# A change to a kernel

A Trainium2 kernel in raw Bass. Each change is traced through the code before it is run; then its result is given, and at the end why.

## The inputs

From the reference program:

~~~python
D_MODEL = 1024
BATCH = 1
SEQ = 2048
DEPTH = 1
DEC_BATCH = 1
DEC_SEQ = 64
PAST_LEN = 1024
CHUNK = 64
A_HEADS = 6
A_HEAD_DIM = 64
A_WIDTH = A_HEADS * A_HEAD_DIM
A_PAST_CHUNKS = 8
A_PAST_ROWS = A_PAST_CHUNKS * CHUNK
A_BAND = A_PAST_ROWS + CHUNK
A_REL_MIN = -(CHUNK - 1)
A_REL_MAX = 128
A_REL_SIZE = A_REL_MAX - A_REL_MIN + 1
ATT_SCALE = A_HEAD_DIM ** -0.5
B_HEADS = 6
B_HEAD_DIM = 64
B_WIDTH = B_HEADS * B_HEAD_DIM
B_GROUPS = 2
B_HPG = B_HEADS // B_GROUPS
B_STATE = 128
B_CONV = 4
B_CONV_DIM = B_WIDTH + 2 * B_GROUPS * B_STATE
SSD_CHUNK = 128
C_GROUPS = 4
C_GROUP_DIM = 64
C_WIDTH = C_GROUPS * C_GROUP_DIM
C_CHUNK = 128
D_MIX = A_WIDTH + B_WIDTH + C_WIDTH
IN_SIZES = (A_WIDTH, A_WIDTH, A_WIDTH, B_WIDTH, B_CONV_DIM, B_HEADS, C_WIDTH, C_WIDTH)
N_IN = 3 * A_WIDTH + B_WIDTH + B_CONV_DIM + B_HEADS + 2 * C_WIDTH
D_FF = 2816
FFN_CONV = 3
DN_ALPHA = (2 * DEPTH) ** 0.25
DN_BETA = (8 * DEPTH) ** -0.25
LN_EPS = 1e-5
RMS_EPS = 1e-5
~~~

The reference program's inputs, by name, type and shape:

~~~text
x_prompt: float32 [1, 2048, 1024]
x_sample: float32 [1, 64, 1024]
cache_attn_k: float32 [1, 1, 512, 6, 64]
cache_attn_v: float32 [1, 1, 512, 6, 64]
state_ssm: float32 [1, 1, 6, 64, 128]
state_ssm_conv: float32 [1, 1, 3, 896]
state_ffn_conv: float32 [1, 1, 2, 5632]
ln_in_g: float32 [1024]
ln_in_b: float32 [1024]
w_in: float32 [1, 1024, 2950]
attn_rel_bias: float32 [1, 6, 192]
ssm_conv_w: float32 [1, 4, 896]
ssm_conv_b: float32 [1, 896]
ssm_dt_bias: float32 [1, 6]
ssm_a_log: float32 [1, 6]
ssm_d: float32 [1, 6]
gmlp_w: float32 [1, 4, 128, 128]
gmlp_b: float32 [1, 4, 128]
mix_norm_g: float32 [1, 1024]
w_out: float32 [1, 1024, 1024]
ln1_g: float32 [1, 1024]
ln1_b: float32 [1, 1024]
ffn_w_in: float32 [1, 1024, 5632]
ffn_conv_w: float32 [1, 3, 5632]
ffn_conv_b: float32 [1, 5632]
ffn_w_out: float32 [1, 2816, 1024]
ln2_g: float32 [1, 1024]
ln2_b: float32 [1, 1024]
~~~

## The kernel

This version passes the check below. Parts that the changes do not touch are left out, as marked.

~~~python
from contextlib import ExitStack
import concourse.bass as bass
from concourse import mybir
F32 = mybir.dt.float32
F32R = mybir.dt.float32r
ALU = mybir.AluOpType
ACT = mybir.ActivationFunctionType
P = 128
D = 1024
KD = D // P
SEQ = 2048
NSMP = 64
ROWS = SEQ + NSMP
NT = SEQ // P
CACHE = 512
HEADS = 6
HD = 64
AW = HEADS * HD
STATE = 128
XBC = AW + 4 * STATE
NXBC = XBC // P
CW = 256
CG = 4
DFF = 2816
# ... lines 25 to 27 left out
MASKED = -1e30
REL = 192
WIN = CACHE + P
# ... lines 31 to 44 left out
class Place:
    def __init__(self, nc, ctx, stage):
        self.nc, self.ctx, self.stage = nc, ctx, stage
    def sb(self, name, shape, dt=F32):
        return self.ctx.enter_context(self.nc.sbuf_tensor(f"{self.stage}_{name}", shape, dt))
    def here(self):
        return -(-self.nc.sbuf_base // 32) * 32
    def over(self, name, at, shape, dt=F32):
        return self.nc.alloc_sbuf_tensor_at(f"{self.stage}_{name}", shape, dt, offset=at)
    def ps(self, name, shape):
        return self.ctx.enter_context(self.nc.psum_tensor(f"{self.stage}_{name}", shape, F32))
    def sem(self, name):
        return self.nc.alloc_semaphore(f"{self.stage}_{name}")
# ... lines 58 to 63 left out
def make_identity(pool, ident, zero_done, ident_done):
    pool.memset(ident[:], 0.0).then_inc(zero_done, 1)
    pool.wait_ge(zero_done, 1)
    pool.affine_select(out=ident[:], in_=ident[:], compare_op=ALU.not_equal, fill=1.0, base=0,
                       pattern=[[-1, P]], channel_multiplier=1).then_inc(ident_done, 1)
def project_rows(nc, d):
    with nc.cleanup_on_exit(), ExitStack() as ctx:
        m = Place(nc, ctx, "pr")
        cols = [(V0, 512), (V0 + 512, 256), (G0, CW), (DT0, HEADS + CW)]
        at = [0, 512, 768, 1024]
# ... lines 74 to 86 left out
        zero_done, ident_done = m.sem("zero_done"), m.sem("ident_done")
# ... lines 88 to 109 left out
        with nc.Block() as block:
            @block.sync
            def _(sp):
# ... lines 113 to 119 left out
                def step(t, p, i):
# ... lines 121 to 129 left out
                    sp.dma_start(d["v_rows"][tile_rows(t), :], v_out[:n, p, :]).then_inc(y_stored[p], 16)
# ... lines 131 to 134 left out
                    sp.dma_start(d["uv_rows"][tile_rows(t), :], uv_out[:n, p, :]).then_inc(y_stored[p], 16)
# ... lines 136 to 257 left out
            def _(pe):
                pe.wait_ge(ident_done, 1)
# ... lines 260 to 267 left out
                def step(t, p, i):
# ... lines 269 to 275 left out
                    outs = [(ps_y[:n, p, b, 0:w], 512 * b, w) for b, w in enumerate((512, 512, HEADS + CW))]
# ... lines 277 to 293 left out
def project_features(nc, d):
    NC_ = NT + 1
    d["sbuf_base"] = nc.sbuf_base
    steps = {name: nc.alloc_sbuf_tensor(f"dt_{name}", [P, NC_, HEADS], F32) for name in ("dt", "dta", "ncum", "ecum", "dts", "etot")}
    d["steps"] = steps
    with nc.cleanup_on_exit(), ExitStack() as ctx:
        m = Place(nc, ctx, "pf")
        GN = 304
        NG = ROWS // GN
        TAIL = SEQ - NG * GN
        NM = (2 * AW + XBC) // P
# ... lines 305 to 316 stand in the diff
        qk_hi, qk_lo = m.sb("qk_hi", [P, 2, GN], F32R), m.sb("qk_lo", [P, 2, GN], F32R)
        cin = m.sb("cin", [P, 2, 3 + GN])
        conv, conv_out = m.sb("conv", [P, 2, GN]), m.sb("conv_out", [P, 2, GN])
        NV = 8 * NXBC
        ident, vec_rows, vecs = m.sb("ident", [P, P]), m.sb("vec_rows", [NV, P]), m.sb("vecs", [P, 8, NXBC])
        taps, shift, halo_smp = vecs[:, 0:4], vecs[:, 4], vecs[:, 5:8]
        halo = m.sb("halo", [P, 3, NXBC])
        ext = m.sb("ext", [HEADS, WIN + P])
        d["bias_rows"] = nc.dram_tensor("pf_bias_rows", (HEADS, P, WIN), F32, kind="Internal").ap()
# ... lines 326 to 328 left out
        zero_done, ident_done = m.sem("zero_done"), m.sem("ident_done")
        vec_loaded, vec_turned, vec_done, halo_zeroed = m.sem("vec_loaded"), m.sem("vec_turned"), m.sem("vec_done"), m.sem("halo_zeroed")
        states_turned, states_done = m.sem("states_turned"), m.sem("states_done")
        dt_loaded, const_done = m.sem("dt_loaded"), m.sem("const_done")
# ... lines 333 to 335 left out
        first_xt_loaded = [m.sem("first_xt_loaded0"), m.sem("first_xt_loaded1")]
        xt_hi_done, xt_lo_done = m.sem("xt_hi_done"), m.sem("xt_lo_done")
        y_done, evac_done, qk_lo_done = m.sem("y_done"), m.sem("evac_done"), m.sem("qk_lo_done")
        halo_in_done, conv_done, tap_done, silu_done = m.sem("halo_in_done"), m.sem("conv_done"), m.sem("tap_done"), m.sem("silu_done")
# ... lines 340 to 346 stand in the diff
            if isinstance(g, int):
                return slice(g * GN, g * GN + width(g))
            return bass.ds(g * GN, GN)
        def groups(eng, step, then=None):
# ... lines 351 to 354 left out
            with eng.Fori(1, NG // 2) as i:
                step(2 * i, 0, i)
                step(2 * i + 1, 1, i)
            step(NG, 0, NG // 2)
        def half_features(e):
            return slice(e * KD // 2, (e + 1) * KD // 2)
        def scale(j):
            return HD ** -0.5 if j < NQK // 2 else 1.0
        def tail(g):
            return isinstance(g, int) and g == NG
        def xbc_count(g, j):
            return (NXBC + 1 - j % 2) // 2 * g + j // 2
        with nc.Block() as block:
            @block.sync
            def _(sp):
                for k in range(KD):
# ... lines 371 to 376 left out
                    rows = slice(k * P, (k + 1) * P)
                    sp.dma_start(w_raw[:, k % 4, 0:2 * AW], d["w_in"][rows, 0:2 * AW]).then_inc(w_loaded[k % 4], 16)
                    sp.dma_start(w_raw[:, k % 4, 2 * AW:], d["w_in"][rows, X0:X0 + XBC]).then_inc(w_loaded[k % 4], 16)
                def step(g, p, i):
                    n = width(g)
                    for j in range(NQK):
                        sp.wait_ge(qk_lo_done, NQK * g + j + 1)
                        alone(sp)
                        rows = slice(j * P, (j + 1) * P)
                        sp.dma_start(d["qk_hi"][rows, gcols(g)], qk_hi[:, j % 2, :n].bitcast(F32)).then_inc(qk_stored[j % 2], 16)
                        sp.dma_start(d["qk_lo"][rows, gcols(g)], qk_lo[:, j % 2, :n].bitcast(F32)).then_inc(qk_stored[j % 2], 16)
                    for j in range(NXBC):
                        sp.wait_ge(silu_done, NXBC * g + j + 1)
# ... lines 390 to 393 left out
                sp.dma_start(d["prompt_ssm_conv"].rearrange("c (m p) -> (c m) p", p=P), states_t[:, 0, :]).then_inc(state_stored, 16)
                sp.dma_start(d["sample_ssm_conv"].rearrange("c (m p) -> (c m) p", p=P), states_t[:, 1, :]).then_inc(state_stored, 16)
                sp.wait_ge(state_stored, 32)
                for p in range(2):
                    sp.wait_ge(qk_stored[p], 32 * (NQK // 2) * (NG + 1))
                    sp.wait_ge(xbc_stored[p], 16 * xbc_count(NG + 1, p))
            @block.gpsimd
            def _(pool):
# ... lines 402 to 404 left out
                pool.dma_start(vec_rows[0:4 * NXBC, :], d["ssm_conv_w"].rearrange("c (m p) -> (c m) p", p=P)).then_inc(vec_loaded, 16)
                pool.dma_start(vec_rows[4 * NXBC:5 * NXBC, :], d["ssm_conv_b"].rearrange("(m p) -> m p", p=P)).then_inc(vec_loaded, 16)
                pool.dma_start(vec_rows[5 * NXBC:, :], d["state_ssm_conv"].rearrange("c (m p) -> (c m) p", p=P)).then_inc(vec_loaded, 16)
                make_identity(pool, ident, zero_done, ident_done)
                pool.dma_start(dt[:, 0:NT, :], d["dt_rows"][0:SEQ, :].rearrange("(t p) h -> p t h", p=P)).then_inc(dt_loaded, 16)
                pool.dma_start(dt[:NSMP, NT, :], d["dt_rows"][SEQ:ROWS, :]).then_inc(dt_loaded, 16)
                pool.dma_start(dt_bias[:], bc_row(d["ssm_dt_bias"], HEADS)).then_inc(dt_loaded, 16)
                pool.dma_start(a_row[:], bc_row(d["ssm_a_log"], HEADS)).then_inc(dt_loaded, 16)
# ... lines 413 to 416 left out
                pool.dma_start(ext[:, WIN - P - 1:WIN - P - 1 + REL], back, allow_slow_non_contiguous=True).then_inc(table_loaded, 16)
                pool.wait_ge(table_loaded, 16)
                lo, hi = WIN - P - 1, WIN - P - 1 + REL
                pool.tensor_copy(ext[:, 0:lo], ext[:, lo:lo + 1].to_broadcast([HEADS, lo]))
                pool.tensor_copy(ext[:, hi:], ext[:, hi - 1:hi].to_broadcast([HEADS, WIN + P - hi])).then_inc(ext_done, 1)
                pool.wait_ge(ext_done, 1)
                pool.dma_start(d["rel_ext"], ext[:]).then_inc(ext_stored, 16)
                pool.wait_ge(ext_stored, 16)
                by_query = bass.AP(d["rel_ext"].tensor, P - 1, [[WIN + P, HEADS], [-1, P], [1, WIN]])
                pool.dma_start(d["bias_rows"], by_query).then_inc(bias_stored, 16)
                def step(g, p, i):
                    if not isinstance(g, int) or g + 2 <= NG:
# ... lines 429 to 431 left out
                pool.wait_ge(w_lo_done, KD)
                pool.memset(ones[:], 1.0).then_inc(zero_done, 1)
                pool.wait_ge(zero_done, 2)
                pool.affine_select(out=upper[:], in_=ones[:], compare_op=ALU.is_ge, fill=0.0, base=0,
# ... lines 436 to 446 stand in the diff
                    act.wait_ge(w_loaded[k % 4], 32 * (k // 4 + 1))
                    act.copy(w_hi[:, k, :], w_raw[:, k % 4, :]).then_inc(w_hi_done, 1)
                    if k in (0, 3):
                        ks = half_features(k // 3)
                        act.wait_ge(first_xt_loaded[k // 3], 16)
                        act.copy(xt_hi[:, 0, ks, :], xt[:, 0, ks, :]).then_inc(xt_hi_done, 1)
                def split_hi(g, p, i):
                    n = width(g)
                    act.wait_ge(xt_loaded[p], 16 * (i + p))
                    wait_if(act, y_done, NM * (g - 1))
                    act.copy(xt_hi[:, p, :, :n], xt[:, p, :, :n]).then_inc(xt_hi_done, 1)
                def step(g, p, i):
                    n = width(g)
                    for j in range(NQK):
                        if not (isinstance(g, int) and g == 0 and j < 2):
                            act.wait_ge(qk_stored[j % 2], 32 * (NQK // 2 * g + j // 2))
                        act.wait_ge(y_done, NM * g + j + 1)
                        act.mul(qk_hi[:, j % 2, :n], ps_y[:, j, :n], scale(j)).then_inc(evac_done, 1)
                    if not tail(g):
                        split_hi(g + 1, 1 - p, i + p)
                    def silu(j):
                        if not (isinstance(g, int) and g == 0 and j < 2):
                            act.wait_ge(xbc_stored[j % 2], 16 * xbc_count(g, j))
                        act.wait_ge(conv_done, NXBC * g + j + 1)
# ... lines 471 to 475 left out
                    for j in range(NXBC):
                        wait_if(act, conv_done, NXBC * g + j - (1 if j != 0 else 0) if j != 1 else NXBC * g)
                        act.wait_ge(y_done, NM * g + NQK + j + 1)
                        y = ps_y[:, (NQK + j) % 8, :n]
                        if tail(g):
                            act.copy(cin[:, j % 2, 3:3 + TAIL], y[:, :TAIL])
                            act.copy(cin[:, j % 2, TAIL + 6:n + 6], y[:, TAIL:]).then_inc(evac_done, 1)
                        else:
                            act.copy(cin[:, j % 2, 3:3 + n], y).then_inc(evac_done, 1)
                        if j >= 1:
                            silu(j - 1)
                    silu(NXBC - 1)
                def exponents():
                    act.wait_ge(dt_loaded, 64)
                    act.activation(a_row[:], a_row[:], ACT.Exp).then_inc(exp_done, 1)
                    act.wait_ge(chain_done, 3)
                    act.activation(ex[:], ex[:], ACT.Exp).then_inc(exp_done, 1)
# ... lines 493 to 496 left out
                act.activation(den[:], num[:], ACT.Exp).then_inc(exp_done, 1)
                act.wait_ge(states_turned, 1)
                for e in range(2):
                    act.copy(states_t[:, e, :], ps_y[0:3 * NXBC, 7, e * P:(e + 1) * P]).then_inc(states_done, 1)
            @block.vector
            def _(dve):
# ... lines 503 to 521 left out
                def step(g, p, i):
                    n = width(g)
                    for j in range(NQK):
                        if not (isinstance(g, int) and g == 0 and j < 2):
                            dve.wait_ge(qk_stored[j % 2], 32 * (NQK // 2 * g + j // 2))
                        dve.wait_ge(evac_done, NM * g + j + 1)
# ... lines 528 to 533 left out
                    for j in range(NXBC):
# ... lines 535 to 538 left out
                        dve.wait_ge(evac_done, NM * g + NQK + j + 1)
# ... lines 540 to 557 left out
                        dve.scalar_tensor_tensor(out=y, in0=c[:, 3:3 + nc_], scalar=taps[:, 3, j:j + 1], in1=y,
                                                 op0=ALU.mult, op1=ALU.add).then_inc(conv_done, 1)
# ... lines 560 to 564 left out
                def time_steps():
# ... lines 566 to 582 left out
                    link(dve.tensor_scalar(a_row[:], a_row[:], -1.0, None, ALU.mult))
                    link(dve.tensor_tensor(dta[:], dt[:], a_row[:].unsqueeze(1).to_broadcast([P, NC_, HEADS]), ALU.mult))
# ... lines 585 to 587 left out
                dve.tensor_scalar(ncum[:], ps_y[:, 6, 0:NC_ * HEADS].rearrange("p (t h) -> p t h", h=HEADS), -1.0, None,
                                  ALU.mult).then_inc(ncum_done, 1)
                dve.wait_ge(ncum_done, 1)
                dve.tensor_tensor(num[:], ncum[:], ps_y[:, 6, P:P + NC_ * HEADS].rearrange("p (t h) -> p t h", h=HEADS),
                                  ALU.add).then_inc(ncum_done, 1)
                dve.wait_ge(exp_done, 3)
                dve.tensor_tensor(dts[:], dt[:], den[:], ALU.mult).then_inc(decay_done, 1)
                dve.wait_ge(decay_done, 1)
            @block.tensor
            def _(pe):
                pe.wait_ge(ident_done, 1)
                pe.wait_ge(vec_loaded, 48)
                pe.transpose(ps_y[:, 7, 0:NV], vec_rows[:], ident[0:NV, 0:NV]).then_inc(vec_turned, 1)
                def step(g, p, i):
# ... lines 602 to 604 left out
                    def product(j, k):
                        c = slice(j * P, (j + 1) * P)
# ... lines 607 to 620 left out
                    for j in range(8 if first else 0, NM):
                        wait_if(pe, evac_done, NM * g + j - 4)
                        if j == NQK - 1:
                            wait_if(pe, qk_lo_done, NQK * g)
                        if j >= 8:
                            pe.wait_ge(qk_lo_done, NQK * g + j - 7)
# ... lines 627 to 638 stand in the diff
class Band:
    def __init__(self, t):
        self.t = t
        self.smp = isinstance(t, int) and t == NT
        self.nb = min(t + 1, 5) if isinstance(t, int) else 5
        self.nq = NSMP if self.smp else P
        self.width = CACHE + NSMP if self.smp else self.nb * P
        self.col0 = 0 if self.smp else WIN - self.width
    def block_rows(self, k):
        return min(P, self.width - k * P)
    def first(self):
        return self.t + 1 - self.nb
    def block(self, k):
        return (k if k < CACHE // P else NT) if self.smp else self.first() + k
    def key_cols(self, c, n):
        if self.smp:
            return slice(c, c + n) if c < CACHE else slice(SEQ + c - CACHE, SEQ + c - CACHE + n)
        at = self.first() * P + c
        return slice(at, at + n) if isinstance(at, int) else bass.ds(at, n)
# ... lines 658 to 667 stand in the diff
        top, ntop, total, inv = (m.sb("top", [P, HEADS]), m.sb("ntop", [P, HEADS]), m.sb("total", [P, HEADS]), m.sb("inv", [P, HEADS]))
        o = m.sb("o", [P, 2, AW])
        k_rows = m.sb("k_rows", [P, 5, AW])
        ps_s, ps_t, ps_o = m.ps("ps_s", [P, 2, 1024]), m.ps("ps_t", [P, 1024]), m.ps("ps_o", [P, 2, 512])
# ... lines 672 to 681 stand in the diff
        rest_turned, rest_done = m.sem("rest_turned"), m.sem("rest_done")
        pv_done, inv_done, o_done = m.sem("pv_done"), m.sem("inv_done"), m.sem("o_done")
        o_stored = [m.sem("o_stored0"), m.sem("o_stored1")]
        rows_turned, rows_done, rows_stored = m.sem("rows_turned"), m.sem("rows_done"), m.sem("rows_stored")
        caches_stored = m.sem("caches_stored")
        LOOP0, LOOP1 = 6, 14
        def tiles(eng, step, before_last=None):
            def straight(t):
                step(Band(t - 1) if t else None, Band(t), Band(t + 1) if t < NT else None, t % 2)
            for t in range(LOOP0):
                straight(t)
            with eng.Fori(LOOP0 // 2, LOOP1 // 2) as i:
                for p in range(2):
                    t = 2 * i + p
                    step(Band(t - 1), Band(t), Band(t + 1), p)
# ... lines 697 to 700 left out
        def heads(eng, step, before_last=None):
            def tile_step(before, cur, after, p):
                for h in range(HEADS):
                    prev = (cur, p, h - 1) if h else (before, 1 - p, HEADS - 1) if before else None
                    nxt, nxt2 = [(cur, p, x) if x < HEADS else (after, 1 - p, x - HEADS) if after else None
                                 for x in (h + 1, h + 2)]
                    step(prev, (cur, p, h), nxt, nxt2)
            tiles(eng, tile_step, before_last)
        def tile_count(b, p, each, ahead=0):
            return each * (b.t // 2 + ahead) if isinstance(b.t, int) else each // 2 * (b.t - p) + each * ahead
        by_head = {name: d[name].rearrange("(h f) c -> f h c", f=HD) for name in ("qk_hi", "qk_lo")}
        def load_queries(eng, b, p):
            done = smp_loaded if b.smp else loaded[p]
            cols = tile_rows(b.t)
# ... lines 715 to 723 stand in the diff
                for at in (0, HD):
                    eng.dma_start(k_part[at:at + HD, :, cols].bitcast(F32), by_head[part][:, HEADS:, cols]).then_inc(done, 16)
        with nc.Block() as block:
            @block.sync
            def _(sp):
                def load(b, p):
# ... lines 730 to 737 stand in the diff
                def load_cache_v():
                    sp.wait_ge(pv_done, HEADS * 8)
                    sp.dma_start(v[:, 0:4, :], d["cache_v"].rearrange("(b p) w -> p b w", p=P)).then_inc(smp_loaded, 16)
                tiles(sp, step, load_cache_v)
                sp.wait_ge(rows_done, 5)
                sp.dma_start(d["prompt_k"].rearrange("(b p) w -> p b w", p=P), k_rows[:, 0:4, :]).then_inc(rows_stored, 16)
                sp.dma_start(d["sample_k"], k_rows[:NSMP, 4, :]).then_inc(rows_stored, 16)
                sp.wait_ge(rows_stored, 32)
# ... lines 746 to 762 stand in the diff
                    pool.dma_start(d["mixed"][tile_rows(b.t), 0:AW], o[:b.nq, p, :]).then_inc(o_stored[p], 16)
# ... lines 764 to 769 stand in the diff
                pool.wait_ge(o_stored[1], 16 * 8)
                pool.wait_ge(caches_stored, 48)
            @block.vector
# ... lines 773 to 779 stand in the diff
                    dve.wait_ge(s_done, n + 1)
                    if isinstance(n, int) and n - 3 < NO_REST:
                        wait_if(dve, turned, n - 2)
                    else:
                        dve.wait_ge(rest_turned, n - 2 - NO_REST)
                    alone(dve)
                    dve.tensor_tensor_reduce(out=s[:b.nq, h % 3, :b.width], in0=ps_s[:b.nq, par, :b.width],
                                             in1=bias[:b.nq, h, b.col0:b.col0 + b.width], scale=1.0, scalar=-3e38,
# ... lines 788 to 791 left out
                def normalise(x):
                    b, p, h = x
                    n, par = HEADS * b.t + h, h % 2
                    if h == 0 and not (isinstance(b.t, int) and b.t < 2):
                        dve.wait_ge(o_stored[p], tile_count(b, p, 16))
# ... lines 797 to 799 left out
                    dve.tensor_scalar(o[:b.nq, p, h * HD:(h + 1) * HD], ps_o[:b.nq, par, 0:HD], inv[:b.nq, h:h + 1],
# ... lines 801 to 816 left out
                add_bias((Band(0), 0, 0))
                add_bias((Band(0), 0, 1))
                def step(prev, cur, nxt, nxt2):
                    if nxt2:
                        add_bias(nxt2)
                    take_rest(cur)
                    if prev:
                        normalise(prev)
                def cache_lo():
                    for h in range(HEADS):
                        dve.wait_ge(cache_hi_done, h + 1)
                        dve.tensor_tensor(k_lo[:, h, 0:CACHE], ps_o[:, h % 2, :], k_hi[:, h, 0:CACHE].bitcast(F32),
                                          ALU.subtract).then_inc(cache_lo_done, 1)
                heads(dve, step, cache_lo)
                normalise((Band(NT), 0, HEADS - 1))
# ... lines 832 to 837 left out
            def _(act):
                def exp(x):
# ... lines 840 to 842 left out
                    act.activation(s[:b.nq, h % 3, :b.width], s[:b.nq, h % 3, :b.width], ACT.Exp,
                                   bias=ntop[:b.nq, h:h + 1],
                                   accum_out=total[:b.nq, h:h + 1]).then_inc(exp_done, 1)
                def take_pt(x):
                    b, p, h = x
                    n, par = HEADS * b.t + h, h % 2
                    act.wait_ge(turned, n + 1)
                    wait_if(act, pv_done, n - 1)
                    nf = min(b.nb, NFIRST)
# ... lines 852 to 858 stand in the diff
                        exp(nxt)
                    take_pt(cur)
                def cache_hi():
                    for h in range(HEADS):
                        act.wait_ge(cache_turned, h + 1)
                        act.copy(k_hi[:, h, 0:CACHE], ps_o[:, h % 2, :]).then_inc(cache_hi_done, 1)
                heads(act, step, cache_hi)
            @block.tensor
            def _(pe):
                pe.wait_ge(ident_done, 1)
                def score(x):
                    b, p, h = x
                    n, par = HEADS * b.t + h, h % 2
                    if h == 0:
# ... lines 873 to 879 stand in the diff
                        w = min(512, b.width - c)
                        out = ps_s[:b.nq, par, c:c + w]
                        pe.matmul(out, queries, k_hi[:, h, b.key_cols(c, w)], start=True, stop=False)
                        last = pe.matmul(out, queries, k_lo[:, h, b.key_cols(c, w)], start=False, stop=True)
                    last.then_inc(s_done, 1)
                def turn(x):
# ... lines 886 to 889 left out
                    for k in range(b.nb):
                        w = b.block_rows(k)
                        at = k * P if k < NFIRST else REST + (k - NFIRST) * P
# ... lines 893 to 895 left out
                        last = pe.transpose(ps_t[:w, at:at + b.nq], s[:b.nq, h % 3, k * P:k * P + w],
                                            ident[:b.nq, :b.nq])
                    last.then_inc(turned if b.nb <= NFIRST else rest_turned, 1)
                def out(x):
# ... lines 900 to 905 left out
                    for k in range(b.nb):
# ... lines 907 to 909 left out
                        vals = v[:w, blk, h * HD:(h + 1) * HD]
                        if not isinstance(blk, int):
                            vals = vals.rearrange("p a c -> p (a c)")
                        last = pe.matmul(ps_o[:b.nq, par, 0:HD], pt[:w, par, k, :b.nq], vals, start=(k == 0), stop=(k == b.nb - 1))
                    last.then_inc(pv_done, 1)
                score((Band(0), 0, 0))
                score((Band(0), 0, 1))
                def step(prev, cur, nxt, nxt2):
                    if nxt2:
                        score(nxt2)
                    turn(cur)
                    if prev:
                        out(prev)
                def turn_cache():
                    pe.wait_ge(cache_loaded, 16 * 8)
                    pe.wait_ge(o_done, HEADS * LOOP1 - 1)
                    for h in range(HEADS):
                        wait_if(pe, cache_lo_done, h - 1)
                        for k in range(CACHE // P):
                            twice = cache[:, k, h].rearrange("p a f -> p (a f)")
# ... lines 930 to 936 left out
                for b in range(5):
                    n = P if b < 4 else NSMP
                    dst = ps_s[:n, b // 2, (b % 2) * 512:(b % 2) * 512 + AW] if b < 4 else ps_t[:n, 0:AW]
                    cols = slice(SEQ - CACHE + b * P, SEQ - CACHE + b * P + n)
# ... lines 941 to 945 left out
def ssd_and_gmlp(nc, d):
    with nc.cleanup_on_exit(), ExitStack() as ctx:
        m = Place(nc, ctx, "sg")
        NC_ = NT + 1
        ident, upper, ones = m.sb("ident", [P, P]), m.sb("upper", [P, P]), m.sb("ones", [P, P])
# ... lines 951 to 966 left out
        zero_done, ident_done, const_done = m.sem("zero_done"), m.sem("ident_done"), m.sem("const_done")
        small_loaded, wt_turned, wt_done = m.sem("small_loaded"), m.sem("wt_turned"), m.sem("wt_done")
        loaded = [m.sem(f"loaded{b}") for b in range(4)]
# ... lines 970 to 989 left out
        def by_head(a):
            return a.rearrange("p (h c) -> p h c", h=HEADS)
        with nc.Block() as block:
            @block.sync
            def _(sp):
                sp.dma_start(d_row[:], bc_row(d["ssm_d"], HEADS)).then_inc(small_loaded, 16)
                sp.dma_start(ws[:], d["gmlp_w"].rearrange("g i j -> i g j")).then_inc(small_loaded, 16)
                def load(t, b):
                    n = n_rows(t)
                    sp.dma_start(xbc[:, b, :, :n], d["xbc_t"][:, :, tile_rows(t)]).then_inc(loaded[b], 16)
                    sp.dma_start(z[:n, b, :], d["z_rows"][tile_rows(t), :]).then_inc(loaded[b], 16)
                    sp.dma_start(uv[:n, b, :], d["uv_rows"][tile_rows(t), :]).then_inc(loaded[b], 16)
# ... lines 1002 to 1020 left out
            def _(pool):
                make_identity(pool, ident, zero_done, ident_done)
                pool.memset(ones[:], 1.0).then_inc(zero_done, 1)
                pool.wait_ge(zero_done, 2)
                pool.affine_select(out=upper[:], in_=ones[:], compare_op=ALU.is_ge, fill=0.0, base=0,
                                   pattern=[[1, P]], channel_multiplier=-1).then_inc(const_done, 1)
# ... lines 1027 to 1038 left out
                def back(t, b, p, i):
                    n = n_rows(t)
                    pool.wait_ge(state_done, NT + 2 if isinstance(t, int) and t == NT else t + 1)
                    pool.tensor_tensor(by_head(decayed[:]), by_head(state[:]), per_head(etot, t), ALU.mult).then_inc(decayed_done, 1)
# ... lines 1043 to 1081 left out
            def _(dve):
                dve.memset(state[:], 0.0).then_inc(state_done, 1)
                def gmlp_weights():
                    dve.wait_ge(wt_turned, 1)
                    dve.tensor_tensor(wt[:], ps_off[:].rearrange("p (g j) -> p g j", g=CG),
                                      upper[:].unsqueeze(1).to_broadcast([P, CG, P]), ALU.mult).then_inc(wt_done, 1)
# ... lines 1088 to 1093 left out
                def differences(t, p):
# ... lines 1095 to 1104 left out
                    dve.tensor_tensor(cbm[:n, p, :, :n], ps_c[:n, 0:2 * P].rearrange("p (g l) -> p g l", g=2)[:, :, :n],
                                      upper[:n, :n].unsqueeze(1).to_broadcast([n, 2, n]), ALU.mult).then_inc(cbm_done, 1)
# ... lines 1107 to 1121 left out
                def step(t, b, p, i):
# ... lines 1123 to 1130 left out
                    dve.tensor_tensor(by_head(y1[:n, :]), by_head(ps_off[:n, 0:AW]), per_head(ecum, t)[:n], ALU.mult).then_inc(y1_done, 1)
# ... lines 1132 to 1152 left out
            def _(pe):
                pe.wait_ge(const_done, 1)
                pe.wait_ge(ident_done, 1)
# ... lines 1156 to 1159 left out
                def front(t, b, p, i):
                    n = n_rows(t)
                    pe.wait_ge(loaded[b], 48 * (i + 1))
# ... lines 1163 to 1222 left out
def mix_out(nc, d):
    with nc.cleanup_on_exit(), ExitStack() as ctx:
# ... lines 1225 to 1236 left out
        zero_done, ident_done = m.sem("zero_done"), m.sem("ident_done")
# ... lines 1238 to 1257 left out
        def early(t):
# ... lines 1259 to 1261 left out
        with nc.Block() as block:
# ... lines 1263 to 1362 left out
            def _(dve):
                def scale(t, p):
# ... lines 1365 to 1367 left out
                    dve.tensor_scalar(ss[:n, 2:3], ss[:n, 2:3], 1.0 / CW, EPS, ALU.mult, ALU.add).then_inc(ms_done, 1)
# ... lines 1369 to 1427 left out
            def _(pe):
                pe.wait_ge(ident_done, 1)
# ... lines 1430 to 1471 left out
def ffn_up(nc, d):
    with nc.cleanup_on_exit(), ExitStack() as ctx:
# ... lines 1474 to 1478 left out
        WX = 356
        MT = 2 * KF
        NU = NQ * KF
        LASTP = SEQ - 2 * PW - 354
        GAP = H + LASTP
# ... lines 1484 to 1498 left out
        part = m.sb("part", [P, 3, WX])
# ... lines 1500 to 1503 left out
        vec_rows, states_t = c[0:2 * MT, :, 0:P], part[0:2 * MT, 0:2, 0:P]
# ... lines 1505 to 1507 left out
        zero_done, ident_done = m.sem("zero_done"), m.sem("ident_done")
# ... lines 1509 to 1517 left out
        tap0_done, tap1_done, conv_done, gate_done, h_done = (m.sem("tap0_done"), m.sem("tap1_done"), m.sem("conv_done"),
# ... lines 1519 to 1553 left out
        with nc.Block() as block:
            @block.sync
            def _(sp):
                def load_half(j, p, half, done):
                    at = j * P + half * DFF
                    cols = slice(at, at + P) if isinstance(at, int) else bass.ds(at, P)
                    sp.dma_start(w_raw[:, p, half], d["ffn_w_in"][:, cols].rearrange("(k p) c -> p k c", p=P)).then_inc(done, 16)
# ... lines 1561 to 1563 left out
                def x_block(slot, ks, g, q, done):
                    r = PW * q + 352 * g + (2 if g and q == NQ - 1 else 0)
                    if g and q == NQ - 1:
                        sp.dma_start(xb[:, slot, :, 0:GAP], d["x1t"][:, ks, r - H:SEQ]).then_inc(done, 16)
                        sp.dma_start(xb[:, slot, :, SMP:SMP + NSMP], d["x1t"][:, ks, SEQ:ROWS]).then_inc(done, 16)
# ... lines 1569 to 1588 left out
                def store_h(q, j):
# ... lines 1590 to 1597 left out
                    else:
                        sp.dma_start(d["h_t"][:, k, r0 + n:SEQ].rearrange("p a c -> p (a c)"), val1[:, :LASTP]).then_inc(h_stored[1], 16)
                        sp.dma_start(d["h_t"][:, k, SEQ:ROWS].rearrange("p a c -> p (a c)"), val1[:, GAP:GAP + NSMP]).then_inc(h_stored[1], 16)
# ... lines 1601 to 1611 left out
                def load_w(q, j, p, slot):
                    sp.wait_ge(mm_done, 7 * (KF * q + j - 2) + slot + 1)
                    alone(sp)
                    sp.dma_start(w[:, p, slot:slot + 1].bitcast(F32).rearrange("p s h k c -> p s (h k c)"),
                                 split_rows(j, slice(slot, slot + 1))).then_inc(w_loaded[p][slot], 16)
# ... lines 1617 to 1645 left out
                sp.dma_start(d["prompt_ffn_conv"].rearrange("c (m p) -> (c m) p", p=P), states_t[:, 0, :]).then_inc(states_stored, 16)
                sp.dma_start(d["sample_ffn_conv"].rearrange("c (m p) -> (c m) p", p=P), states_t[:, 1, :]).then_inc(states_stored, 16)
# ... lines 1648 to 1682 left out
            def _(act):
# ... lines 1684 to 1709 left out
                def tap0(q, j, which, out, src):
# ... lines 1711 to 1713 left out
                    act.activation(out, src[:, 0:n], ACT.Identity, bias=one(vecs[:, 3, :], mt), scale=one(vecs[:, 0, :], mt)).then_inc(tap0_done, 1)
# ... lines 1715 to 1722 left out
                def silu_c12(q, j):
                    u = KF * q + j
                    n = width(q)
                    act.wait_ge(conv_done, 4 * u + 3)
# ... lines 1727 to 1738 left out
                def body(q, j, p):
# ... lines 1740 to 1772 left out
                    act.wait_ge(conv_done, 4 * u + 1)
# ... lines 1774 to 1796 left out
                def keep_states(src, mt):
                    for e in range(2):
                        at = GAP - 2 + e
# ... lines 1800 to 1807 left out
                act.copy(states_t[:, 0, :], ps_v[0:2 * MT, 0:P]).then_inc(states_done, 1)
                act.copy(states_t[:, 1, :], ps_v[0:2 * MT, P:2 * P]).then_inc(states_done, 1)
            @block.vector
            def _(dve):
# ... lines 1812 to 1844 left out
                def taps(q, j, order, out, src):
# ... lines 1846 to 1852 left out
                    dve.scalar_tensor_tensor(out=out, in0=src[:, 2:2 + n], scalar=one(vecs[:, 2, :], mt), in1=out, op0=ALU.mult,
                                             op1=ALU.add).then_inc(conv_done, 1)
                def products_h(q, j, p):
# ... lines 1856 to 1859 left out
                    dve.wait_ge(conv_done, 4 * u + 4)
# ... lines 1861 to 1943 left out
            def _(pe):
# ... lines 1945 to 1960 left out
                def body(q, j, p):
                    u = KF * q + j
                    wait_if(pe, conv_done, 4 * (u - 2) + 4)
# ... lines 1964 to 1966 left out
                    if is_first(q, j):
                        pe.wait_ge(ident_done, 1)
# ... lines 1969 to 1987 left out
def ffn_down(nc, d):
    with nc.cleanup_on_exit(), ExitStack() as ctx:
# ... lines 1990 to 2035 left out
        with nc.Block() as block:
# ... lines 2037 to 2088 left out
            def _(act):
                def hi(x):
                    act.wait_ge(h_loaded[x.slot], 16 * x.loads)
# ... lines 2092 to 2228 left out
~~~

## The check

Each version is built for the chip and then run in the instruction-level simulator with its race detector on. The run must end, and the outputs must be finite and agree with the reference within bounds. A version can fail by a data race, a semaphore race, a deadlock, NaN or inf, wrong values, a read of memory that it has not written, or a refusal by the build. The simulator fills memory that was never written with NaN and refuses most reads of bytes that still belong to an earlier tile. The race detector takes semaphore waits and drains, with what follows from them, as order. Queue order serves between TensorE's matmuls and transposes, except in the row-tile case below; on another engine it does not order a compute instruction's write after an earlier compute instruction's read, whatever the distance. It also counts as data races, when nothing orders them, two engines on one PSUM bank and 32-partition quadrant, reads included; two matmuls from different row tiles of one tiling mode into one bank and quadrant; and two Pool instructions in which different Q7 cores both read or both write the same 16 partitions, the cores being counted from each operand's start partition. A wait on an engine's compute instruction covers its earlier compute instructions. Most reads of SBUF or PSUM bytes last written under another tensor's name are refused, padding included.

## Change 1, to the kernel above

~~~diff
--- before.py
+++ after.py
@@ -305,12 +305,15 @@
         NQK = 2 * AW // P
         W = 2 * AW + XBC
         dt, dta, ncum, ecum, dts, etot = (steps[name] for name in ("dt", "dta", "ncum", "ecum", "dts", "etot"))
-        dt_bias, a_row = m.sb("dt_bias", [P, HEADS]), m.sb("a_row", [P, HEADS])
         raw_at = m.here()
         w_raw = m.sb("w_raw", [P, 4, W])
-        ex, w2, num, den = (m.over(name, raw_at + 512 * i, [P, NC_, HEADS]) for i, name in enumerate(("ex", "w2", "num", "den")))
-        ones, upper = m.over("ones", raw_at + 2048, [P, P]), m.over("upper", raw_at + 2560, [P, P])
-        states_t = m.over("states_t", raw_at + 3072, [3 * NXBC, 2, P])
+        dt_bias, a_row = m.sb("dt_bias", [P, HEADS]), m.sb("a_row", [P, HEADS])
+        bias = m.over("bias", raw_at, [P, HEADS, WIN])
+        d["bias"], d["bias_at"] = bias, raw_at
+        spare = raw_at + 4 * HEADS * WIN
+        ex, w2, num, den = (m.over(name, spare + 512 * i, [P, NC_, HEADS]) for i, name in enumerate(("ex", "w2", "num", "den")))
+        ones, upper = m.over("ones", spare + 2048, [P, P]), m.over("upper", spare + 2560, [P, P])
+        states_t = m.over("states_t", spare + 3072, [3 * NXBC, 2, P])
         w_hi, w_lo = m.sb("w_hi", [P, KD, W], F32R), m.sb("w_lo", [P, KD, W], F32R)
         xt = m.sb("xt", [P, 2, KD, GN])
         xt_hi, xt_lo = m.sb("xt_hi", [P, 2, KD, GN], F32R), m.sb("xt_lo", [P, 2, KD, GN], F32R)
@@ -340,7 +343,8 @@
         qk_stored = [m.sem("qk_stored0"), m.sem("qk_stored1")]
         xbc_stored = [m.sem("xbc_stored0"), m.sem("xbc_stored1")]
         state_stored = m.sem("state_stored")
-        table_loaded, ext_done, ext_stored, bias_stored = m.sem("table_loaded"), m.sem("ext_done"), m.sem("ext_stored"), m.sem("bias_stored")
+        table_loaded, ext_done, ext_stored = m.sem("table_loaded"), m.sem("ext_done"), m.sem("ext_stored")
+        bias_stored, bias_loaded = m.sem("bias_stored"), m.sem("bias_loaded")
         def width(g):
             return ROWS - NG * GN if isinstance(g, int) and g == NG else GN
         def gcols(g):
@@ -436,11 +440,16 @@
                                    pattern=[[1, P]], channel_multiplier=-1).then_inc(const_done, 1)
                 step(0, 0, 0)
                 step(1, 1, 0)
+                pool.wait_ge(bias_stored, 16)
+                pool.dma_start(bias[:], d["bias_rows"].rearrange("h p c -> p h c")).then_inc(bias_loaded, 16)
                 with pool.Fori(1, NG // 2 - 1) as i:
                     step(2 * i, 0, i)
                     step(2 * i + 1, 1, i)
                 step(NG - 2, 0, NG // 2 - 1)
-                pool.wait_ge(bias_stored, 16)
+                pool.wait_ge(bias_loaded, 16)
+                pool.wait_ge(const_done, 1)
+                pool.memset(bias[0:64, :, WIN - 64:], MASKED)
+                pool.memset(bias[64:P, :, 0:64], MASKED)
             @block.scalar
             def _(act):
                 for k in range(KD):
@@ -627,12 +636,13 @@
                         for k in range(KD):
                             product(j, k)
                 groups(pe, step)
-                pe.wait_ge(conv_done, NXBC * (NG + 1))
+                pe.wait_ge(evac_done, NM * NG + NQK + 1)
                 pe.wait_ge(const_done, 1)
                 pe.wait_ge(dta_all_done, 1)
                 flat = dta[:].rearrange("p t h -> p (t h)")
                 pe.matmul(ps_y[:, 6, 0:NC_ * HEADS], upper[:], flat, start=True, stop=True)
                 pe.matmul(ps_y[:, 6, P:P + NC_ * HEADS], ones[:], flat, start=True, stop=True).then_inc(cum_done, 1)
+                pe.wait_ge(conv_done, NXBC * (NG + 1))
                 for e, rows in enumerate((halo[:].rearrange("p a b -> p (a b)"), halo_smp.rearrange("p a b -> p (a b)"))):
                     last = pe.transpose(ps_y[0:3 * NXBC, 7, e * P:(e + 1) * P], rows, ident[:])
                 last.then_inc(states_turned, 1)
@@ -658,10 +668,11 @@
 def attention(nc, d):
     with nc.cleanup_on_exit(), ExitStack() as ctx:
         m = Place(nc, ctx, "at")
+        assert m.here() == d["bias_at"]
+        bias, bias_place = d["bias"], m.sb("bias_place", [P, HEADS, WIN])
         k_hi, k_lo, v = m.sb("k_hi", [P, HEADS, ROWS], F32R), m.sb("k_lo", [P, HEADS, ROWS], F32R), m.sb("v", [P, NT + 1, AW])
         q, q_smp = m.sb("q", [P, 2, HEADS, P], F32R), m.sb("q_smp", [P, HEADS, NSMP], F32R)
         cache = m.sb("cache", [P, 4, HEADS, 2, HD])
-        bias = m.sb("bias", [P, HEADS, WIN])
         ident, ident_r = m.sb("ident", [P, P]), m.sb("ident_r", [P, HD], F32R)
         s = m.sb("s", [P, 3, WIN])
         pt = m.sb("pt", [P, 2, 5, P])
@@ -672,10 +683,9 @@
         NFIRST, REST = 3, 512
         NO_REST = HEADS * NFIRST
         zero_done, ident_done, ident_r_done = m.sem("zero_done"), m.sem("ident_done"), m.sem("ident_r_done")
-        bias_loaded, bias_done = m.sem("bias_loaded"), m.sem("bias_done")
         cache_loaded, cache_turned, cache_hi_done, cache_lo_done = (
             m.sem("cache_loaded"), m.sem("cache_turned"), m.sem("cache_hi_done"), m.sem("cache_lo_done"))
-        loaded = [m.sem("loaded0"), m.sem("loaded1")]
+        loaded, early_loaded = [m.sem("loaded0"), m.sem("loaded1")], m.sem("early_loaded")
         smp_loaded = m.sem("smp_loaded")
         s_done, biased, ntop_done, exp_done = m.sem("s_done"), m.sem("biased"), m.sem("ntop_done"), m.sem("exp_done")
         turned, pt_done = m.sem("turned"), m.sem("pt_done")
@@ -715,9 +725,19 @@
             for part, at in (("qk_hi", 0), ("qk_lo", HD)):
                 dst = q_smp[at:at + HD, :, :] if b.smp else q[at:at + HD, p, :, :]
                 eng.dma_start(dst.bitcast(F32), by_head[part][:, 0:HEADS, cols]).then_inc(done, 16)
+            if is_early(b):
+                return
             blk = slice(b.t, b.t + 1) if isinstance(b.t, int) else bass.ds(b.t, 1)
             eng.dma_start(v[:b.nq, blk, :], d["v_rows"][cols, :].rearrange("(a p) w -> p a w", a=1)).then_inc(done, 16)
+        EARLY = 4
+        def is_early(b):
+            return isinstance(b.t, int) and 0 < b.t < EARLY
+        def loads(b, p):
+            early = 5 * 16 * len(range(1 + (1 - p), min(b.t + 1, EARLY) if isinstance(b.t, int) else EARLY, 2))
+            return tile_count(b, p, 16 * 7, 1) - early
         def load_keys(eng, b, p):
+            if is_early(b):
+                return
             done = smp_loaded if b.smp else loaded[p]
             cols = tile_rows(b.t)
             for part, k_part in (("qk_hi", k_hi), ("qk_lo", k_lo)):
@@ -730,8 +750,14 @@
                     load_queries(sp, b, p)
                     load_keys(sp, b, p)
                 load_keys(sp, Band(0), 0)
+                load_queries(sp, Band(1), 1)
+                cols = slice(P, EARLY * P)
+                for part, k_part in (("qk_hi", k_hi), ("qk_lo", k_lo)):
+                    for at in (0, HD):
+                        sp.dma_start(k_part[at:at + HD, :, cols].bitcast(F32), by_head[part][:, HEADS:, cols]).then_inc(early_loaded, 16)
+                sp.dma_start(v[:, 1:EARLY, :], d["v_rows"][cols, :].rearrange("(a p) w -> p a w", p=P)).then_inc(early_loaded, 16)
                 def step(before, cur, after, p):
-                    if after is not None:
+                    if after is not None and not (isinstance(after.t, int) and after.t == 1):
                         wait_if(sp, s_done, HEADS * cur.t)
                         alone(sp) if not isinstance(cur.t, int) else None
                         load(after, 1 - p)
@@ -746,17 +772,14 @@
             @block.gpsimd
             def _(pool):
                 make_identity(pool, ident, zero_done, ident_done)
-                pool.wait_ge(ident_done, 1)
-                pool.wait_ge(bias_loaded, 16)
-                pool.memset(bias[0:64, :, WIN - 64:], MASKED)
-                pool.memset(bias[64:P, :, 0:64], MASKED).then_inc(bias_done, 1)
-                for k in range(CACHE // P):
-                    for twice in range(2):
-                        pool.dma_start(cache[:, k, :, twice, :], d["cache_k"][k * P:(k + 1) * P, :].rearrange(
-                            "p (h f) -> p h f", h=HEADS)).then_inc(cache_loaded, 16)
-                pool.dma_start(d["prompt_v"], d["v_rows"][SEQ - 512:SEQ, :]).then_inc(caches_stored, 16)
-                pool.dma_start(d["sample_v"], d["v_rows"][SEQ:ROWS, :]).then_inc(caches_stored, 16)
-                pool.dma_start(d["sample_gmlp_v"], d["uv_rows"][SEQ:ROWS, CW:]).then_inc(caches_stored, 16)
+                def move_caches():
+                    for k in range(CACHE // P):
+                        for twice in range(2):
+                            pool.dma_start(cache[:, k, :, twice, :], d["cache_k"][k * P:(k + 1) * P, :].rearrange(
+                                "p (h f) -> p h f", h=HEADS)).then_inc(cache_loaded, 16)
+                    pool.dma_start(d["prompt_v"], d["v_rows"][SEQ - 512:SEQ, :]).then_inc(caches_stored, 16)
+                    pool.dma_start(d["sample_v"], d["v_rows"][SEQ:ROWS, :]).then_inc(caches_stored, 16)
+                    pool.dma_start(d["sample_gmlp_v"], d["uv_rows"][SEQ:ROWS, CW:]).then_inc(caches_stored, 16)
                 def store_o(b, p):
                     pool.wait_ge(o_done, HEADS * (b.t + 1))
                     alone(pool)
@@ -764,6 +787,8 @@
                 def step(before, cur, after, p):
                     if before is not None:
                         store_o(before, 1 - p)
+                    if isinstance(cur.t, int) and cur.t == LOOP0 - 1:
+                        move_caches()
                 tiles(pool, step)
                 store_o(Band(NT), 0)
                 pool.wait_ge(o_stored[0], 16 * 9)
@@ -773,7 +798,6 @@
             def _(dve):
                 dve.wait_ge(ident_done, 1)
                 dve.tensor_copy(ident_r[:], ident[:, 0:HD]).then_inc(ident_r_done, 1)
-                dve.wait_ge(bias_done, 1)
                 def add_bias(x):
                     b, p, h = x
                     n, par = HEADS * b.t + h, h % 2
@@ -852,7 +876,6 @@
                     act.copy(pt[:, par, 0:nf, :b.nq],
                              ps_t[:, 0:nf * P].rearrange("p (b c) -> p b c", b=nf)[:, :, :b.nq]).then_inc(pt_done, 1)
                 load_queries(act, Band(0), 0)
-                act.dma_start(bias[:], d["bias_rows"].rearrange("h p c -> p h c")).then_inc(bias_loaded, 16)
                 exp((Band(0), 0, 0))
                 def step(prev, cur, nxt, nxt2):
                     if nxt:
@@ -873,7 +896,9 @@
                         if b.smp:
                             pe.wait_ge(smp_loaded, 16 * 8)
                         else:
-                            pe.wait_ge(loaded[p], tile_count(b, p, 16 * 7, 1))
+                            pe.wait_ge(loaded[p], loads(b, p))
+                            if is_early(b) and b.t == 1:
+                                pe.wait_ge(early_loaded, 16 * 5)
                     wait_if(pe, biased, n - 1)
                     queries = q_smp[:, h, :] if b.smp else q[:, p, h, :]
                     for c in range(0, b.width, 512):
~~~

### Trace

1. Hunks in order.
 - 305: `dt_bias, a_row` move behind `w_raw`; `bias` is laid over `raw_at`; `ex` to `den`, `ones`, `upper`, `states_t` move to `spare`.
 - 340: semaphore `bias_loaded` is added.
 - 436: Pool loads `bias` from `bias_rows` after `step(1, 1, 0)`; two memsets end its queue.
 - 627: TensorE waits `evac_done` before the matmuls into bank 6; the `conv_done` wait moves behind them.
 - 658: an address assertion; `bias_place` reserves the bytes first.
 - 672: `bias_loaded`, `bias_done` are removed, `early_loaded` added.
 - 715/730: keys and values of tiles 1 to 3 move to a bulk load; `loads` counts.
 - 746/764: the masks leave, and `move_caches` runs at tile 5.
 - 773/852/873: DVE's bias wait and ACT's bias DMA go; TensorE waits `loads` and `early_loaded`.

2. Sizes in hunk 1. W = 768 + 896 = 1664, so a `w_raw` slot is 6656 B and the tensor 26624 B. `bias` is 6*640*4 = 15360 B. `spare` is raw_at+15360. `ex` to `den` need 17*6*4 = 408 B each at a pitch of 512. `ones` sits at +2048, `upper` at +2560, `states_t` at +3072 with 1024 B, ending at 4096. Total 19456 < 26624, and nothing overlaps. 15360 is a multiple of 32. SBUF need is unchanged in both stages: two small tensors changed order, and `bias_place` replaces a `bias` of the same shape.

3. Could a late reader of `w_raw` meet the bias DMA? `bias` covers slots 0, 1 and part of 2, last filled with k = 4, 5, 6. Pool passes `pool.wait_ge(w_lo_done, KD)` before it memsets `ones`. That is eight low parts. The DVE lines that form them are left out, but the pre-existing memset of `ones` over the same tensor needed the same order. The new tensors at `spare` lie in slot 2 (13312 to 19968), where they were in slot 0; a wait for all eight k covers both slots. The first DVE writers of `ex` to `den` come with `time_steps`, whose place of call is left out; `ones` and `upper` are behind the Pool wait. Closed on the printed wait.

4. Is the DRAM read ordered? `bias_rows` is written with `.then_inc(bias_stored, 16)`; the new load follows `pool.wait_ge(bias_stored, 16)` directly. The Trainium skill's page on DMA says a DMA that reads what an earlier DMA wrote needs the first one's full completion count. It has it. Shapes: "h p c -> p h c" gives [128,6,640], equal to `bias[:]`. The DMA is plain and contiguous by 2560 B rows. No cycle arises: the DMA that raises `bias_stored` stands earlier in Pool's own queue.

5. The two memsets follow `pool.wait_ge(bias_loaded, 16)`, so the load has landed. Q7 cores: `bias[0:64]` uses cores 0 to 3 on partitions 0 to 63, `bias[64:P]` cores 0 to 3 on partitions 64 to 127. The preceding `affine_select` into `upper` has cores 4 to 7 on 64 to 127. Different cores on the same partitions would be a race; `pool.wait_ge(const_done, 1)` closes it, and it covers the earlier Pool instructions too. The two memsets share no partition block.

6. The memsets carry no increment. What orders them before DVE's read of `bias` in `attention`, and before `make_identity` there, whose cores 4 to 7 write partitions 64 to 127? Only the end of `nc.Block()` and the cleanup. Printed code shows DVE ending with `dve.wait_ge(decay_done, 1)` on itself, which raises doubt whether the block end alone is enough. The body of the block exit is not printed. An all-engine barrier is described as drain plus wait, and the check takes drains as order; stages reuse the same SBUF bytes and clear semaphores across that point, so some such barrier has to stand there. A barrier by sequencer-only increments would not cover completion, as the skill's PSUM page warns. The suspicion stays as the main residue, leaning towards closed.

7. Same address and name? `steps` is allocated before `cleanup_on_exit`, and `raw_at` is taken with nothing allocated in the stage yet. In `attention`, `m.here()` is taken at the same base, so the assertion holds provided that nothing is allocated permanently between. Bytes are written under `pf_bias` and read through `d["bias"]`, the same tensor; `bias_place` is never written or read. All partitions and columns are written by the DMA. Nothing else in `attention` lies there, since `bias_place` reserves it. The caller's stage order is left out; definition order puts `attention` next.

8. TensorE hunk. NM = 13, NQK = 6, NG = 6. Product 6 of a group is the only one in bank 6 (6, then 14 > 12). The wait is evac_done ≥ 13*6+6+1 = 85. ACT increments once per product, the tail's two copies once together, so 85 means xbc j = 0 of the last group has been copied out, and with it bank 6. Could DVE still read bank 6? Its qk loop, whose reads are left out, runs over products 0 to 5; its xbc part waits on `evac_done`, which fits reading `cin`, not PSUM, though lines 540 to 557 are left out; the printed tap reads `c`. Bank 7 is written only after `conv_done` ≥ 49, which needs all evacuations. Two `start=True` matmuls in bank 6 use disjoint columns (0 to 101, 128 to 229), each complete alone, so the cleared bits do no harm. ACT's evacuation does not depend on what was moved, so no cycle arises.

9. Counts of `loaded`. A full tile is 7 DMAs = 112, an early one 2 = 32.
 - t=0: range(2,1,2) is empty: 112.
 - t=1: 112-80 = 32.
 - t=2: 224-80 = 144 = 112+32.
 - t=3: 224-160 = 64.
 - t=4: 336-80 = 256 = 112+32+112.
 - t=5: 336-160 = 176 = 32+32+112.
 - Loop, t=6: 56*6+112-80 = 368 = 112+32+112+112. t=7: 56*6+112-160 = 288 = 32+32+112+112.
 - t=15: 56*14+112-160 = 736 = 64+6*112.
 All match. Tile 16 uses `smp_loaded`, 8 DMAs as before.

10. Could increments of a later tile meet an earlier wait? Tile 2 is issued at cur=1 after s_done ≥ 6, when TensorE has passed its wait for 112 on `loaded[0]`. Tile 3 is issued after s_done ≥ 12, past the wait for 32 on `loaded[1]`. Tile 1 is issued before the loop and skipped at cur=0 by `after.t == 1`. No shared fill.

11. Bulk load: cols 128 to 511. The key slices are [64,6,384] on both sides; `v[:, 1:4, :]` is [128,3,384] on both sides. Four key DMAs plus one value DMA give 80, equal to `16 * 5`. TensorE waits for it at tile 1 before the first score on block 1, and `out` of tiles 1 to 3 is later on the same engine. Block 0 comes from tile 0's own load. Tile 4 and later load in full. `is_early` is defined before any call. No key or value destination is written twice by the bulk and tile loads.

12. `move_caches` fires once, at cur.t = 5; loop indices are not ints and tiles 14 to 16 differ. It gives `cache_loaded` 128 = `16 * 8` and `caches_stored` 48. Its waiters come after the loops, so no cycle. Pool's `store_o` is only delayed by issuing.

13. Removed waits: DVE no longer waits `bias_done`, but its first bias access waits `s_done`, and the data comes from the previous stage. Pool's removed `ident_done` wait served the memset of partitions 64 to 127, which has left too. No printed line still uses the removed names.

14. Weighing: counts, shapes, space and semaphore phases all close. The riskiest new access is DVE's read of `bias` in `attention` after the unsignalled memset. It rests on the block-end barrier with drain, not on a printed line; a failure would appear there as a data race. The forecast is a pass.

Verdict before the run: it passes the check (chance of passing: 77 in 100).

### Result

The version passed the check. It also gave the right result on a Trainium2 chip.

## Why change 1 passed

A near version read memory that it had not written, or went out of bounds:

~~~text
RuntimeError: Attempt to read data for sbuf tensor at_bias (id: 57) accessed memory that's potentially conflicting with
  - pf_bias_1278 (line 53, 
~~~

From that version to this one:

~~~diff
--- before.py
+++ after.py
@@ -309,5 +309,6 @@
         w_raw = m.sb("w_raw", [P, 4, W])
         dt_bias, a_row = m.sb("dt_bias", [P, HEADS]), m.sb("a_row", [P, HEADS])
-        bias, d["bias_at"] = m.over("bias", raw_at, [P, HEADS, WIN]), raw_at
+        bias = m.over("bias", raw_at, [P, HEADS, WIN])
+        d["bias"], d["bias_at"] = bias, raw_at
         spare = raw_at + 4 * HEADS * WIN
         ex, w2, num, den = (m.over(name, spare + 512 * i, [P, NC_, HEADS]) for i, name in enumerate(("ex", "w2", "num", "den")))
@@ -669,5 +670,5 @@
         m = Place(nc, ctx, "at")
         assert m.here() == d["bias_at"]
-        bias = m.sb("bias", [P, HEADS, WIN])
+        bias, bias_place = d["bias"], m.sb("bias_place", [P, HEADS, WIN])
         k_hi, k_lo, v = m.sb("k_hi", [P, HEADS, ROWS], F32R), m.sb("k_lo", [P, HEADS, ROWS], F32R), m.sb("v", [P, NT + 1, AW])
         q, q_smp = m.sb("q", [P, 2, HEADS, P], F32R), m.sb("q_smp", [P, HEADS, NSMP], F32R)
~~~

The change moves the load and masking of `bias` into `project_features` and reads the result in `attention`. The easiest place to break is the tensor name. The bytes are written by the DMA into `bias[:]` and by the two Pool memsets, all on the tensor made with `m.over("bias", raw_at, [P, HEADS, WIN])`, stage name `pf_bias`.

`bias, bias_place = d["bias"], m.sb("bias_place", [P, HEADS, WIN])` keeps it right. The first part reads through the same tensor. The second only reserves the 6*640*4 = 15360 B per partition, so that no other `attention` tensor lands there. `assert m.here() == d["bias_at"]` ties the reserve to that address.

The near version had the same assertion but read through a new `m.sb("bias", ...)`, named `at_bias`. Its message names `at_bias` as the tensor read and `pf_bias_1278` as the conflict. The reader is likely the `in1=bias[...]` operand of `tensor_tensor_reduce` in `add_bias`.

The deciding rule is the check's own: most reads of SBUF or PSUM bytes last written under another tensor's name are refused. It is a rule about names. Address and shape agree in both versions, so the near version might well be sound on a chip; that is not run.

The trace in hindsight. The forecast was right. Step 7 decided it: "Bytes are written under `pf_bias` and read through `d["bias"]`, the same tensor; `bias_place` is never written or read", which is exactly what separates the two versions. The recounts hold: 19456 B against 26624 B, `evac_done` 85, and `loads` of 112, 32, 144, 64, 256, 176, 368, 288 and 736. Step 6 rested on the unprinted exit of `nc.Block()`; the race detector found no race there, which settles that doubt for the check. Step 7 assumed the order of stages, and the passing build settles the assertion. Steps 3 and 8 leaned partly on left-out DVE lines, and the run reported no race there. Step 14 ranked the stage barrier above the tensor name as the main risk, a matter of weight.

To carry over. When a buffer filled in one stage is read in a later one, check that the read goes through the very tensor that was written, and that nothing else is placed on those bytes until then; here the later stage reserves them under a name it does not access. An equal address and shape do not satisfy this checker.
